# A change to a kernel

A Trainium2 kernel in raw Bass. Each change is traced through the code before it is run; then its result is given, and at the end why.

## The inputs

From the reference program:

~~~python
D_MODEL = 1024
BATCH = 1
SEQ = 256
DEPTH = 1
DEC_BATCH = 8
DEC_SEQ = 8
PAST_LEN = 2048
PAGE_SIZE = 128
D_CONF = D_MODEL
CONF_KERNEL = 31
D_SSM = D_MODEL
SSM_HEAD_DIM = 64
SSM_HEADS = D_SSM // SSM_HEAD_DIM
SSM_GROUPS = 2
SSM_HPG = SSM_HEADS // SSM_GROUPS
SSM_STATE = 128
SSM_CONV = 4
SSD_CHUNK = 128
XBC_DIM = D_SSM + 2 * SSM_GROUPS * SSM_STATE
D_MIX = D_CONF + D_SSM
IN_COLS = 2 * D_CONF + D_SSM + XBC_DIM + SSM_HEADS
MOE_GROUPS = 4
EXPERTS_PER_GROUP = 8
N_EXPERTS = MOE_GROUPS * EXPERTS_PER_GROUP
TOP_K_INNER = 2
D_EXPERT = D_MODEL // 2
EPS = 1e-6
kernel_name = 'hymba_conformer_ssd_hmoe_step'
~~~

The reference program's inputs, by name, type and shape:

~~~text
x_prompt: float32 [1, 256, 1024]
x_sample: float32 [8, 8, 1024]
state_conf_conv: float32 [1, 8, 30, 1024]
state_ssm_conv: float32 [1, 8, 3, 1536]
state_ssm: float32 [1, 8, 16, 64, 128]
ln_mix: float32 [1, 1024]
w_in: float32 [1, 1024, 4624]
conf_dw_w: float32 [1, 31, 1024]
conf_dw_b: float32 [1, 1024]
conf_ln_g: float32 [1, 1024]
conf_ln_b: float32 [1, 1024]
ssm_conv_w: float32 [1, 4, 1536]
ssm_conv_b: float32 [1, 1536]
ssm_dt_bias: float32 [1, 16]
ssm_a_log: float32 [1, 16]
ssm_d: float32 [1, 16]
ssm_norm_g: float32 [1, 1024]
w_out: float32 [1, 2048, 1024]
ln_ffn: float32 [1, 1024]
router_group_w: float32 [1, 1024, 4]
router_group_b: float32 [1, 4]
router_expert_w: float32 [1, 4, 1024, 8]
router_expert_b: float32 [1, 4, 8]
expert_w_gate: float32 [1, 32, 1024, 512]
expert_w_up: float32 [1, 32, 1024, 512]
expert_w_down: float32 [1, 32, 512, 1024]
ln_final: float32 [1024]
~~~

## The kernel

This version passes the check below. Parts that the changes do not touch are left out, as marked.

~~~python
from contextlib import ExitStack
import concourse.bass as bass
from concourse import mybir
ALU = mybir.AluOpType
ACT = mybir.ActivationFunctionType
AX = mybir.AxisListType
F32 = mybir.dt.float32
I32 = mybir.dt.int32
P = 128
D = 1024
KD = D // P
TP = 256
NB, TB = 8, 8
TS = NB * TB
T = TP + TS
TILES = [(0, 128), (128, 128), (256, 64)]
NC = D // P
# ... lines 18 to 20 left out
SH = SW - 1
H, HD, NS, G = 16, 64, 128, 2
XBC = D + 2 * G * NS
XC_N = XBC // P
C_UA, C_UB, C_Z, C_X, C_DT = 0, D, 2 * D, 3 * D, 3 * D + XBC
SEQ_W = HIST + TB
U_W = HIST + TP + NB * SEQ_W
XSEQ_W = SH + TB
X_W = SH + TP + NB * XSEQ_W
EPS = 1e-6
NE, EG, NG = 32, 8, 4
FE = 512
CAP = 64
# ... lines 34 to 36 left out
R = 6
UNIT = 4096
UNITS = ["ub0", "ua0", "ub1", "ua1", "x0", "x1", "x2", "z0", "z1", "o0", "o1", "o2", "o3"]
N_MIX = len(UNITS)
LATE = NE - 8
# ... lines 42 to 46 left out
EXPERT = expert_units()
E_AT = {unit: j for j, unit in enumerate(EXPERT)}
# ... lines 49 to 54 left out
        for c0 in (4 * half, 4 * half + 2):
# ... lines 56 to 112 left out
    for n, (name, _) in enumerate(JOBS):
# ... lines 114 to 131 left out
def moe_jobs():
    tokens = lambda i: [("tokens", (i, h), "xgt", 2 * i + h + 1) for h in range(2)]
    down = lambda i: [("down", 2 * i + j, "yo", 2 * i + j + 1) for j in range(2)]
# ... lines 135 to 146 left out
def build(nc, A, O):
    hn_dram = nc.dram_tensor("hn_scratch", (T, D), F32).ap()
    with ExitStack() as ctx:
# ... lines 150 to 152 left out
        def S(name):
            if name not in sems:
                sems[name] = ctx.enter_context(nc.semaphore("s_" + name))
            return sems[name]
        bank = [ctx.enter_context(nc.psum_tensor(f"bank{i}", [P, 512], F32)) for i in range(8)]
        ring = sb("ring", [P, R, UNIT])
        xv = sb("x_v_y", [P, 3 * D + 2 * NC * T])
        xtf, vy = xv[:, 0:3 * D], xv[:, 3 * D:]
        xt = xtf.rearrange("p (r d) -> p r d", r=3)
        ra = sb("region_a", [P, NC * U_W + KD * T])
        rb = sb("region_b", [P, XC_N * X_W])
        zz = sb("zz", [P, NC, T])
        xcx = sb("xcx", [P, XC_N * (T + SH + TS)])
# ... lines 166 to 170 left out
        zf, vf, xcf, yf = flat(zz), vy[:, 0:NC * T], xcx[:, 0:XC_N * T], vy[:, NC * T:]
        ident = sb("ident", [P, P])
        masks = sb("masks", [P, 5 * P])
        tri, later, before, ones = (masks[:, P * i:P * i + P] for i in range(4))
# ... lines 175 to 185 left out
        ssq = sb("ssq", [P, 8])
        rst = sb("rst", [P, 8])
# ... lines 188 to 192 left out
        u = ra[:, 0:NC * U_W].rearrange("p (c t) -> p c t", c=NC)
        u_seq = u[:, :, HIST + TP:].rearrange("p c (b w) -> p c b w", b=NB)
        ht = ra[:, NC * U_W:].rearrange("p (k t) -> p k t", k=KD)
        xb = rb[:, :].rearrange("p (c t) -> p c t", c=XC_N)
# ... lines 197 to 204 left out
        wdt = xtf[:, 2304:2304 + KD * H].rearrange("p (k h) -> p k h", k=KD)
        us_rows = xcf[0:HIST + TS, 0:D]
        dtr = yf[:, 0:T]
        xdt = [ring[:, 0, 2 * D:3 * D], rb[:, D:2 * D]]
        xdt2 = rb[:, 2 * D:2 * D + 512]
        bm = rb[:, 2560:3072].rearrange("p (b n) -> p b n", b=NB // 2)
        bt = [xtf[:, 2816:3072], rb[:, 3072:3328]]
        bt2 = rb[:, 3584:3712]
        cbm2 = rb[:, 3712:3776]
        cbm = [xsf[:, G * P * r:G * P * r + G * P].rearrange("p (g i) -> p g i", g=G) for r in range(2)]
        seg = [ra[:, H * P * r:H * P * r + H * P].rearrange("p (h i) -> p h i", h=H) for r in range(2)]
        seg2 = ra[:, 4096:4608].rearrange("p (h i) -> p h i", h=H // G)
        yob = ra[:, 4096:4608]
        h0t = [ra[:, D * i:D * i + D] for i in range(4)]
        smask = [ring[:, 5, H * P * r:H * P * r + H * P].rearrange("p (h i) -> p h i", h=H) for r in range(2)]
        smask2 = xtf[:, 2304:2816].rearrange("p (h i) -> p h i", h=H // G)
        xw = [ring[:, 4, D * r:D * r + D] for r in range(2)]
        xw2 = xtf[:, 2304:2816]
        cm = ring[:, 4, 2 * D:2 * D + G * 576].rearrange("p (g x) -> p g x", g=G)
        eb = ring[:, 0, 0:D].rearrange("p (c i) -> p c i", c=NC)
        hp = ring[:, 0, D:2 * D].rearrange("p (c n) -> p c n", c=NC)
        hpt = ring[:, 0, 2 * D:3 * D].rearrange("p (c n) -> p c n", c=NC)
        xcs = ring[:, 0, 3 * D + T:3 * D + T + 5 * P]
        lnr = ring[:, 0, 3 * D:3 * D + T]
        dtk2, dta2, eat, dte2 = (dt2[:, i, :] for i in range(4))
        ebd = sp[:, 0:2, :].rearrange("p a b -> p (a b)")[:, 0:TS].rearrange("p (c b) -> p c b", c=NC)
        h0 = [ring[:, (N_MIX + c // 4) % R, D * (c % 4):D * (c % 4) + D].rearrange("p (b n) -> p b n", b=NB)
              for c in range(NC)]
        vsq = yt
# ... lines 234 to 240 stand in the diff
        hidt_more = xcx[:, 4096:4352].rearrange("p (k s) -> p k s", k=4)
        own_half = [slice(CAP * b, CAP * b + CAP) for b in range(2)]
        sil = [ra[own_half[b], UNIT:UNIT + 512] for b in range(2)]
        hid = [ra[own_half[b], UNIT + 512:UNIT + 1024] for b in range(2)]
        yo = zf[:, D:2 * D]
        yo_more = [zf[0:CAP, 512:1024], zf[0:CAP, 2048:2560]]
        wr = zf[:, 2048:2048 + KD * 36].rearrange("p (k n) -> p k n", k=KD)
        rbias = zf[:, 2336:2372]
        gfin, gfin_few = ra[:, 0:D], ra[:, D:D + 512]
        y_rows, y_few, junk = (vy[:, D:3 * D].rearrange("p (r d) -> p r d", r=2), vy[:, 3 * D:3 * D + 512],
                               vy[:, 3 * D + 512:4 * D])
        at = [UNIT]
        def moe(n):
            at[0] += n
            assert at[0] <= NC * U_W + KD * T
            return ra[:, at[0] - n:at[0]]
# ... lines 257 to 261 left out
        og, sg4, t4 = (r3(moe(3 * NG)) for _ in range(3))
        le, o1, o2, s8, t8 = (r3(moe(3 * EG)) for _ in range(5))
        t32 = r3(moe(3 * NE))
        at[0] = UNIT + 1024
        cols = moe(3 * 16).rearrange("p (n r) -> p n r", r=3)
        val = moe(2 * 3 * 2 * NE).rearrange("p (o u c e) -> p o u c e", o=2, u=3, c=2)
        osel = zf[:, 0:2 * 3 * CAP].rearrange("p (o u s) -> p o u s", o=2, u=3)
        first = zf[:, 2048:2048 + 3 * P].rearrange("p (u s) -> p u s", u=3)
        first_off, first_at = (zf[:, 2048 + 3 * P + 6 * b:2048 + 3 * P + 6 * b + 6].rearrange("p (u j) -> p u j", u=3)
                               for b in range(2))
        slotno = moe(CAP)
# ... lines 273 to 277 left out
        pair_tok, pair_w = moe(NE // 2), moe(NE // 2)
        gcur = [moe(1).bitcast(I32) for _ in range(2)]
        mcount = moe(1).bitcast(I32)
        wait_word = moe(6)
# ... lines 282 to 287 stand in the diff
            return bank[M[kind, at] % 3]
        def job_free(pe, kind, at):
            n = M[kind, at]
            if n >= 3:
# ... lines 292 to 295 left out
        def toks(r):
            return slice(TILES[r][0], TILES[r][0] + TILES[r][1])
        def bc(ap, shape):
            return ap.to_broadcast(shape)
        def wait(eng, sem, value):
            if isinstance(value, int) and value <= 0:
                return
            eng.wait_ge(sem, value)
        def wait_apart(eng, sem, value):
            eng.wait_ge(S("ident"), 1)
            eng.wait_ge(sem, value)
# ... lines 307 to 313 left out
        def got(eng, *name):
            eng.wait_ge(filled, J[name] + 1)
# ... lines 316 to 319 left out
        def after_read(eng, *name):
            eng.wait_ge(*read_of(name))
        ring_in = [S(f"ring_in{s}") for s in range(R)]
        def landed(eng, unit):
            n = UNITS.index(unit)
# ... lines 325 to 341 stand in the diff
        w_in = A["w_in"][0].rearrange("(p k) c -> p k c", k=KD)
        w_out = A["w_out"][0].rearrange("(c p) n -> p c n", p=P)
        def expert_src(m, e):
            w = [A["expert_w_gate"], A["expert_w_up"], A["expert_w_down"]][m % 3]
            v = w[0, e] if isinstance(e, int) else w[0, bass.ds(e, 1)].rearrange("e a b -> (e a) b")
            return v.rearrange("(p k) f -> p (k f)", p=P)
        @block.sync
        def _(sp_):
            def load_x(r, sem):
                t0, n = TILES[r]
                src = A["x_prompt"][0, t0:t0 + n, :] if r < 2 else A["x_sample"].rearrange("b t d -> (b t) d")
                sp_.dma_start(xt[0:n, r, :], src).then_inc(sem, 16)
# ... lines 354 to 359 left out
            def slot_free(n):
                if n >= R:
                    old = UNITS[n - R]
                    if old == "o3":
                        sp_.wait_ge(filled, J[("outs",)] + 1)
                    elif old[0] == "o":
                        sp_.wait_ge(S("wo_used"), int(old[1]) + 1)
                    else:
                        sp_.wait_ge(filled, J[last[old]] + 1)
            def load_unit(n):
                kind, i = UNITS[n][:-1], int(UNITS[n][-1])
                if kind == "o":
                    dst, src = ring[:, n % R, :].rearrange("p (c n) -> p c n", c=4), w_out[:, 4 * i:4 * i + 4, :]
                else:
                    c0 = col[kind] + 512 * i
                    dst, src = ring[:, n % R, :].rearrange("p (k c) -> p k c", k=KD), w_in[:, :, c0:c0 + 512]
                if n == 0:
                    sp_.dma_start(dst[:, 0:KD // 2, :], src[:, 0:KD // 2, :]).then_inc(S("first_unit"), 16)
                    dst, src = dst[:, KD // 2:, :], src[:, KD // 2:, :]
                sp_.dma_start(dst, src).then_inc(ring_in[n % R], 16)
            n_o0 = UNITS.index("o0")
            for n in range(n_o0 + 1):
                slot_free(n)
                load_unit(n)
                if n == 1:
                    def ld(dst, src):
                        r0, n_rows = 0, dst.shape[0]
                        while r0 < n_rows:
                            n_ = next(m for m in (112, 16, 8, 4, 2, 1) if m <= n_rows - r0)
                            sp_.dma_start(dst[r0:r0 + n_, :], src[r0:r0 + n_, :]).then_inc(S("par_in"), 16)
# ... lines 390 to 393 left out
                        ld(pst[row:row + 1, :], A[name])
                    ld(sst[0:SW, :], A["ssm_conv_w"][0])
                    ld(sst[SW:SW + 1, :], A["ssm_conv_b"])
# ... lines 397 to 404 stand in the diff
                for c in range(4 * half, 4 * half + 4):
                    sp_.dma_start(h0[c], pair(A["state_ssm"], c)).then_inc(S(f"h0_in{half}"), 16)
            load_states(0)
# ... lines 408 to 422 left out
            load_expert(0)
            for c in range(NC):
                sp_.wait_ge(S("h0_new"), c + 1)
                sp_.dma_start(pair(O["new_ssm_sample"], c), h0[c]).then_inc(S(f"h0_out{c // 4}"), 16)
                if c == 1:
                    slot_free(N_MIX + 2)
                    load_expert(1)
                if c == 3:
                    sp_.wait_ge(S("h0_out0"), 64)
                    load_expert(2)
                if c == 4:
                    slot_free(N_MIX + 3)
                    load_expert(3)
            sp_.wait_ge(filled, J[("sts", NC - 1, 1)] + 1)
            load_x(2, S("x_again"))
# ... lines 438 to 457 stand in the diff
            sp_.wait_ge(S("gu_done"), 1)
            for j in (n_slot, n_slot + 1):
                load_half(j, 1, expert_in[j % n_slot])
            def place_free(j):
                m, e = EXPERT[j - n_slot]
                sp_.wait_ge(S("gu_done") if m < 2 else S("dn_done"), e + 1)
            for j in range(n_slot + 2, len(EXPERT)):
                m, e = EXPERT[j]
                if m == 2 or e < LATE:
                    place_free(j)
                    load_expert(j)
                elif m == 0:
                    for h in range(2):
                        for j_ in (j, j + 1):
                            if h == 0:
                                place_free(j_)
                            load_half(j_, h, S(f"late_half{e}") if h == 0 else expert_in[j_ % n_slot])
# ... lines 475 to 483 left out
            with sp_.If(over > CAP):
                sp_.wait_ge(S("dn_done"), NE)
                with sp_.Fori(0, MAXPASS - 1) as q:
                    with sp_.Fori(0, NE) as e:
                        sp_.wait_ge(S("sl_next"), q * NE + e + 1)
                        for m in range(3):
                            sp_.dma_start(ring[:, m, :], expert_src(m, e)).then_inc(S("sl_w"), 16)
# ... lines 491 to 501 left out
        def _(pool):
# ... lines 503 to 509 left out
            pool.memset(ssq[:, 7:8], EPS).then_inc(S("eps"), 1)
# ... lines 511 to 606 left out
            pool.dma_start(wr[:, :, 0:NG], A["router_group_w"][0].rearrange("(p k) n -> p k n", k=KD))\
                .then_inc(S("wr_in"), 16)
            for g in range(NG):
                pool.dma_start(wr[:, :, NG + EG * g:NG + EG * g + EG],
                               A["router_expert_w"][0, g].rearrange("(p k) n -> p k n", k=KD))\
# ... lines 612 to 616 left out
            pool.iota(slotno.rearrange("p (h j i) -> p h j i", h=2, i=2),
                      [[CAP // 2, 2], [1, CAP // 4], [CAP // 4, 2]], base=0,
                      channel_multiplier=0, allow_small_or_imprecise_dtypes=True)
            pool.iota(desc4, [[-1, NG]], base=NG, channel_multiplier=0, allow_small_or_imprecise_dtypes=True)
            pool.iota(desc8, [[-1, EG]], base=EG, channel_multiplier=0, allow_small_or_imprecise_dtypes=True)
            pool.iota(tokid, [[P, 3]], base=-int(BIG), channel_multiplier=1, allow_small_or_imprecise_dtypes=True)
            pool.iota(tokno, [[1, T]], base=0, channel_multiplier=0, allow_small_or_imprecise_dtypes=True)
# ... lines 624 to 631 stand in the diff
            for i in range(NE // 2):
                wait(pool, S("xg_T"), 2 * i)
                pool.indirect_dma_start(gat, None, hn_dram[:, :],
                                        bass.IndirectOffsetOnAxis(ap=gpair[:, i:i + 1], axis=0),
                                        bounds_check=T - 1, oob_is_err=False).then_inc(S("gath"), 16)
                if i == 0:
                    pool.memset(wait_word[:, 0:1], 0.0).then_inc(S("gath_begun"), 1)
# ... lines 639 to 641 left out
            with pool.If(over > CAP):
                pool.wait_ge(S("xg_T"), NE)
                pool.memset(gat[0:CAP, :], 0.0).then_inc(S("sl_next"), 1)
                with pool.Fori(0, MAXPASS - 1) as q:
                    pool.wait_ge(S("sl_idx"), q + 1)
                    carry_wait(2)
                    with pool.Fori(0, NE) as e:
# ... lines 649 to 652 left out
                        pool.indirect_dma_start(gat[0:CAP, :], None, hn_dram[:, :],
                                                bass.IndirectOffsetOnAxis(ap=gcur[0][0:CAP, 0:1], axis=0),
# ... lines 655 to 659 left out
        def _(pe):
            pe.wait_ge(S("ident"), 1)
            for r, (t0, n) in enumerate(TILES):
                pe.wait_ge(S("xn"), r + 1)
                for q in range(2):
                    pt = take(pe, "xt", r, q)
                    for k in range(4):
                        ins = pe.transpose(pt[:, P * k:P * k + n], xt[0:n, r, 4 * q + k:D:KD], ident[0:n, 0:n])
                    ins.then_inc(filled, 1)
            pe.wait_ge(*read_of(("xt", 2, 1)))
            def project(name, unit, c):
                pt = take(pe, *name)
                first = name == ("in", "b", 0)
                if first:
                    pe.wait_ge(S("first_unit"), 16)
                    w, m = ring[:, 0, :].rearrange("p (k c) -> p k c", k=KD)[:, :, 0:P], P
                else:
                    w, m = landed(pe, unit).rearrange("p (k c) -> p k c", k=KD)[:, :, P * c:P * c + P], P
                for k in range(KD):
                    if first and k == KD // 2:
# ... lines 680 to 899 left out
            for i in range(NB // 2):
                for b in STATE_ORDER[2 * i + 2:2 * i + 4]:
                    states_T(b)
                for g in range(G):
                    for j in range(2):
                        b = STATE_ORDER[2 * i + j]
                        after_read(pe, "h0T", b, g)
                        rows, c0 = TS * g + 32 * j, TS * b + 32 * j
# ... lines 908 to 927 left out
            def out_rows(c, r, q):
                w = landed(pe, f"o{c // 4}").rearrange("p (c n) -> p c n", c=4)[:, c % 4, 512 * q:512 * q + 512]
                mix = vv[:, c, toks(r)] if c < NC else yt[:, c - NC, toks(r)]
                dst = ob[2 * r + q][:, :] if r < 2 else ob[4][64 * q:64 * q + 64, :]
                return pe.matmul(dst, mix, w, start=c == 0, stop=c == 2 * NC - 1)
            for c in range(2 * NC - 4):
# ... lines 934 to 940 left out
                if c % 4 == 3:
                    ins.then_inc(S("wo_used"), 1)
# ... lines 943 to 960 left out
            def h2_T(r):
                n = TILES[r][1]
                pe.wait_ge(S("x2"), r + 1)
                for q in range(2):
                    pt = take(pe, "h2", r, q)
                    for k in range(4):
                        ins = pe.transpose(pt[:, P * k:P * k + n], xt[0:n, r, 4 * q + k:D:KD], ident[0:n, 0:n])
                    ins.then_inc(filled, 1)
            def logits(pt, r):
                t0, n = TILES[r]
                for k in range(KD):
                    if k % 4 == 0:
                        after_read(pe, "h2", r, k // 4)
                    ins = pe.matmul(pt[0:n, 36 * r:36 * r + 36], h2t[:, k, t0:t0 + n], wr[:, k, :],
                                    start=k == 0, stop=k == KD - 1)
# ... lines 976 to 989 left out
            def residual(r, halves=range(2)):
                n = TILES[r][1]
                pe.wait_ge(S("x2"), r + 1)
                for q in halves:
# ... lines 994 to 1000 stand in the diff
            def counts(m, r, to, n=1, **st):
                k = TILES[r][1]
                return pe.matmul(pt[:, NE * to:NE * (to + n)].rearrange("p (a e) -> p a e", e=NE), m[0:k, :],
                                 bc(aa[0:k, r:r + 1, :], [k, n, NE]), **st)
# ... lines 1005 to 1010 left out
            residual(2)
# ... lines 1012 to 1017 left out
            residual(1, [1]).then_inc(S("kept"), 1)
            def slot_values(pt):
                for n_, (r, w) in enumerate([(r, w) for r in range(3) for w in range(2)]):
                    n = TILES[r][1]
                    for h in range(2):
                        ins = pe.matmul(pt[CAP * h:CAP * h + CAP, 0:2 * NE], osel[0:n, w, r, :],
# ... lines 1024 to 1029 left out
            pe.wait_ge(free["act"], len([1 for _, who in JOBS if who == "act"]))
            def tokens_T(i, h):
                to = job_free(pe, "tokens", (i, h))
                for k in range(4):
                    ins = pe.transpose(to[:, P * k:P * k + P], gat[:, 4 * h + k:D:KD], ident[:, :])
                ins.then_inc(S("xg_T"), 1)
            def tokens_T_more():
                for k in range(KD):
                    ins = pe.transpose(b_t[:, CAP * k:CAP * k + CAP], gat[0:CAP, k:D:KD], ident[0:CAP, 0:CAP])
# ... lines 1039 to 1041 left out
            def gate_up(to, x, wg, wu, first=False, late=None):
                for k in range(KD):
                    st = dict(start=k == 0, stop=k == KD - 1)
                    if first and k == 4:
                        pe.wait_ge(S("xgt"), 2)
# ... lines 1047 to 1054 stand in the diff
            def hidden_T(i):
                to = job_free(pe, "hidden", i)
                pe.wait_ge(S("hid"), 2 * i + 2)
                for k in range(4):
                    ins = pe.transpose(to[:, P * k:P * k + P], hid_pair[:, k:FE:4], ident[:, :])
                ins.then_inc(S("hid_T"), 1)
            def hidden_T_more():
                for k in range(4):
                    ins = pe.transpose(b_t[:, CAP * k:CAP * k + CAP], hid[0][:, k:FE:4], ident[0:CAP, 0:CAP])
                return ins
            def down(to, x, wd):
# ... lines 1066 to 1078 stand in the diff
                w_down = expert_landed(pe, 2, e)
                pe.wait_ge(S("hidt"), e // 2 + 1)
                down(job_free(pe, "down", e), hidt[:, :, own_half[e % 2]], w_down).then_inc(S("dn_done"), 1)
            def to_tile(rows, of, r, q, end=False):
                t0, n = TILES[r]
                dst = acc[2 * r + q][:, :] if r < 2 else acc[4][TS * q:TS * q + TS, :]
                return pe.matmul(dst, rows[:, t0:t0 + n], of[q][0:rows.shape[0], :], start=False, stop=end)
# ... lines 1086 to 1091 left out
            def combine(i, part):
                if part == 0:
                    pe.wait_ge(S("places"), i + 1)
                    pe.wait_ge(S("yo"), 2 * i + 2)
                ins = to_tokens(back[i % 2], yo_of, (PARTS[:3], PARTS[3:5], PARTS[5:])[part])
                if part == 2:
# ... lines 1098 to 1102 left out
            for i in range(NE // 2):
                for e in (2 * i, 2 * i + 1):
                    if i and e % 2:
                        combine(i - 1, 0)
# ... lines 1107 to 1113 stand in the diff
                    gate_up(to, xgt[:, :, own_half[e % 2]], gate, up, first=e == 0,
                            late=e if e >= LATE else None).then_inc(S("gu_done"), 1)
                more = i + 1 < NE // 2
# ... lines 1117 to 1132 left out
            down_half(job_free(pe, "down", NE - 1), hidt[:, :, own_half[1]], w_down, 0).then_inc(S("dn_half"), 1)
            pe.wait_ge(S("hidt"), NE // 2)
            down_half(job_bank("hidden", NE // 2 - 1), hidt[:, :, own_half[1]], w_down, 1).then_inc(S("dn_done"), 1)
            with pe.If(over > CAP):
                pe.wait_ge(S("yo"), NE)
                with pe.Fori(0, MAXPASS - 1) as q:
                    pe.wait_ge(S("sl_osel"), q + 1)
                    slot_values(b_gu).then_inc(S("sl_slots"), 1)
                    wait_apart(pe, S("sl_idx"), q + 1)
                    with pe.Fori(0, NE) as e:
                        n = q * NE + e
                        pe.wait_ge(S("sl_g"), 16 * (n + 1))
                        carry_wait()
# ... lines 1146 to 1156 stand in the diff
            pe.wait_ge(S("yo"), NE - 1)
            pe.wait_ge(S("yo_half"), 1)
            for r in range(2):
# ... lines 1160 to 1166 left out
        def _(act):
            act.dma_start(lnmix[:, :], A["ln_mix"].rearrange("a (p k) -> (a p) k", k=KD)).then_inc(S("mix_in"), 16)
            act.wait_ge(S("eps"), 1)
            act.activation(rst[:, 7:8], ssq[:, 7:8], ACT.Sqrt)
            for r, (t0, n) in enumerate(TILES):
                act.wait_ge(S(f"x_in{r}"), 16)
                act.activation(yf[0:n, D:2 * D], xt[0:n, r, :], ACT.Square, accum_out=ssq[0:n, r:r + 1])\
                    .then_inc(S("sq"), 1)
                act.wait_ge(S("sq"), r + 1)
                act.activation(rst[:, r:r + 1], ssq[:, r:r + 1], ACT.Sqrt, scale=1.0 / D, bias=ssq[:, 7:8])\
                    .then_inc(S("rt"), 1)
            act.wait_ge(S("rinv_in"), 1)
            act.activation(xt[0:TS, 2, :], xt[0:TS, 2, :], ACT.Copy, scale=rst[0:TS, 5:6]).then_inc(S("xn"), 1)
            act.wait_ge(ring_in[0], 16)
            ld = lambda dst, src: act.dma_start(dst, src).then_inc(S("ssm_in"), 16)
# ... lines 1182 to 1186 left out
            ld(lnffn[:, :], A["ln_ffn"].rearrange("a (p k) -> (a p) k", k=KD))
            def glu_parts(c0):
                for c in (c0, c0 + 1):
# ... lines 1190 to 1192 left out
                for c in (c0, c0 + 1):
                    pt = got(act, "in", "a", c)
                    wait(act, S("glu"), c - 1)
                    act.activation(uac[c % 2], pt[:, 0:T], ACT.Copy).then_inc(free["act"], 1)
            act.wait_ge(filled, J[("xt", 2, 1)] + 1)
# ... lines 1198 to 1201 left out
            act.activation(par[:, :, :], v[:, :, N_SPAR:], ACT.Copy).then_inc(S("par"), 1)
            act.wait_ge(S("consts"), 1)
            def state_cols(v, c0, n):
                act.activation(spar[:, c0:c0 + n, :], v[:, :, 0:SW + 1], ACT.Copy)
# ... lines 1206 to 1237 left out
            for c in range(XC_N):
                pt = got(act, "in", "x", c)
                act.activation(xb[:, c, SH:SH + TP], pt[:, 0:TP], ACT.Copy)
                act.activation(xs[:, c, :], pt[:, TP - SH:T], ACT.Copy).then_inc(free["act"], 1)
                if c == 3:
# ... lines 1243 to 1245 left out
                    act.activation(sp[:, 1, :], sp[:, 0, :], ACT.Exp, scale=-1.0).then_inc(S("dt_exp"), 1)
# ... lines 1247 to 1264 left out
            def quarters(name, dst):
                act.activation(dst, got(act, name)[:, 0:T], ACT.Copy, scale=1.0 / 32).then_inc(free["act"], 1)
# ... lines 1267 to 1298 left out
            act.activation(vsq, vv[:, :, :], ACT.Square).then_inc(S("vsq"), 1)
            z_tile(6, ACT.Copy)
# ... lines 1301 to 1304 left out
            act.activation(lnr, got(act, "var")[:, 0:T], ACT.Sqrt, scale=1.0 / D, bias=ssq[:, 7:8])\
                .then_inc(free["act"], 1)
            z_tile(7, ACT.Copy)
            for q in range(2):
                act.activation(yt[:, 4 * q:4 * q + 4, toks(0)], c4(got(act, "yd", 0, q)), ACT.Copy)\
                    .then_inc(free["act"], 1)
            for q in range(2):
                act.activation(hp[:, 4 * q:4 * q + 4, :], c4(got(act, "st", 0, q)), ACT.Copy).then_inc(free["act"], 1)
# ... lines 1313 to 1321 left out
            for q in range(2):
                act.activation(hpt[:, 4 * q:4 * q + 4, :], c4(got(act, "hpT", q)), ACT.Copy).then_inc(free["act"], 1)
# ... lines 1324 to 1326 left out
            def v_silu(c):
                act.activation(vv[:, c, :], vv[:, c, :], ACT.Silu, scale=par[:, c, R_LNG:R_LNG + 1],
# ... lines 1329 to 1331 left out
            for c, b in enumerate(STATE_ORDER):
# ... lines 1333 to 1335 left out
                act.activation(h0t[c % 4][:, 0:512], pt[:, :], ACT.Copy).then_inc(free["act"], 1)
# ... lines 1337 to 1339 left out
            act.activation(sq, yt[:, :, :], ACT.Square).then_inc(S("ysq"), 1)
            quarters("rms4", rs[:, 0, :])
            quarters("rms14", rs[:, 1, :])
            for g, name in enumerate(("rms", "rms1")):
                pt = got(act, name)
                act.activation(rs[:, g, :], pt[:, 0:T], ACT.Sqrt, scale=1.0 / (D // G), bias=ssq[:, 7:8])\
                    .then_inc(free["act"], 1)
            def square2(r):
                n = TILES[r][1]
                act.wait_ge(S("x2"), r + 1)
                act.activation(zf[0:n, 0:D], xt[0:n, r, :], ACT.Square, accum_out=ssq[0:n, r:r + 1])\
                    .then_inc(S("sq2"), 1)
                act.wait_ge(S("sq2"), r + 1)
                act.activation(rst[:, r:r + 1], ssq[:, r:r + 1], ACT.Sqrt, scale=1.0 / D, bias=ssq[:, 7:8])\
                    .then_inc(S("rt2"), 1)
# ... lines 1355 to 1367 stand in the diff
            act.activation(cols[:, M_E, :], cols[:, M_D, :], ACT.Exp).then_inc(S("e_exp"), 1)
            def silu(e):
                b = e % 2
                act.wait_ge(S("gu_done"), e + 1)
                wait(act, S("hid"), e - 1)
                act.activation(sil[b], job_bank("gate", e)[0:CAP, :], ACT.Silu).then_inc(S("sil"), 1)
            def rows_back(e):
                act.wait_ge(S("dn_done"), e + 1)
                pt = job_bank("down", e)
                for q in range(2):
                    ins = act.activation(yo[own_half[e % 2], 512 * q:512 * q + 512],
                                         pt[CAP * q:CAP * q + CAP, :], ACT.Copy)
                ins.then_inc(S("yo"), 1)
            for i in range(NE // 2):
# ... lines 1382 to 1385 left out
                act.activation(hidt, job_bank("hidden", i)[:, :].rearrange("p (k s) -> p k s", k=4), ACT.Copy)\
# ... lines 1387 to 1391 left out
            with act.If(over > CAP):
                with act.Fori(0, MAXPASS - 1) as q:
                    with act.Fori(0, NE) as e:
                        n = q * NE + e
                        act.wait_ge(S("sl_gu"), n + 1)
                        act.activation(sil[0], b_gu[0:CAP, :], ACT.Silu).then_inc(S("sl_sil"), 1)
                        act.wait_ge(S("sl_hT"), n + 1)
                        act.activation(hidt_more, b_t[:, 0:4 * CAP].rearrange("p (k s) -> p k s", k=4), ACT.Copy)\
                            .then_inc(S("sl_hidt"), 1)
            act.activation(ssq[:, 6:7], ssq[:, 7:8], ACT.Sqrt)
            def square3(m, i, to):
                act.wait_ge(S("summed"), i + 1)
                act.activation(junk, acc[m][:, :], ACT.Square, accum_out=to).then_inc(S("sq3"), 1)
                act.wait_ge(S("sq3"), i + 1)
            def part(to, of, rows):
                act.activation(to, of, ACT.Identity, scale=1.0 / D, bias=ssq[rows, 7:8]).then_inc(S("part3"), 1)
            def root(to, of, rest, n):
                act.wait_ge(S("part3"), n)
                act.activation(to, of, ACT.Sqrt, scale=1.0 / D, bias=rest).then_inc(S("rt3"), 1)
            square3(0, 0, ssq[:, 0:1])
            part(rst[:, 7:8], ssq[:, 0:1], slice(0, P))
            square3(2, 1, ssq[:, 1:2])
            part(ssq[:, 5:6], ssq[:, 1:2], slice(0, P))
            square3(1, 2, ssq[:, 3:4])
# ... lines 1416 to 1428 left out
        def _(dve):
# ... lines 1430 to 1455 left out
            dve.reciprocal(rst[:, 5:6], rst[:, 2:3]).then_inc(S("rinv_in"), 1)
# ... lines 1457 to 1459 left out
            def conv(src, dst, w, bias_row, taps, chunks, ready, sem, step, between=None):
                n = 0
                for c0 in range(0, chunks, 2):
# ... lines 1463 to 1465 left out
                    for k in range(taps):
                        for c in (c0, c0 + 1):
                            v, acc = src[:, c, k:k + TP], bank[6 + c % 2][:, 0:TP]
                            o = acc if k < taps - 1 else dst[:, c, 0:TP]
                            if k == 0:
                                wait(dve, sem, c - 1)
                                ins = dve.tensor_scalar(o, v, w[:, c, 0:1], w[:, c, bias_row:bias_row + 1],
                                                        ALU.mult, ALU.add)
                            else:
                                dve.wait_ge(step, n if k == taps - 1 and c > c0 else n - 1)
# ... lines 1476 to 1479 left out
                            else:
                                ins.then_inc(sem, 1)
# ... lines 1482 to 1643 left out
            def inverse(r):
                dve.wait_ge(S("rt2"), r + 1)
                dve.reciprocal(rst[:, 3 + r:4 + r], rst[:, r:r + 1]).then_inc(S("rinv"), 1)
# ... lines 1647 to 1702 left out
            tt_(first.rearrange("p u (j s) -> p u j s", j=2), bc(slotno.unsqueeze(1).unsqueeze(1), [P, 3, 2, CAP]),
                bc(first_at.unsqueeze(3), [P, 3, 2, CAP]), ALU.is_equal).then_inc(S("first"), 1)
# ... lines 1705 to 1717 left out
            tt_(val[:, :, :, 1, :], ee, bc(cols[:, M_W1:M_W2 + 1, :].unsqueeze(3), [P, 2, 3, NE]), ALU.mult)
            after_read(dve, "rank")
            link(dve.tensor_reduce(places_of, tee, AX.X, ALU.add))
# ... lines 1721 to 1726 stand in the diff
            after_read(dve, "first")
            link(dve.tensor_reduce(cols[:, M_T, 0:1], cnt, AX.X, ALU.max))
            dve.tensor_copy(mcount, cols[:, M_T, 0:1]).then_inc(S("count_ready"), 1)
# ... lines 1730 to 1733 left out
            def pair_values(pt):
                for j in range(2):
                    rows = slice(CAP * j, CAP * j + CAP)
# ... lines 1737 to 1739 left out
            def pair_indices(pt):
                for j in range(2):
                    rows = slice(CAP * j, CAP * j + CAP)
# ... lines 1743 to 1752 left out
            def tokens_more():
                return tt_(xgt_more, b_t[:, :].rearrange("p (k s) -> p k s", k=KD),
                           bc(lnffn[:, :].unsqueeze(2), [P, KD, CAP]), ALU.mult)
# ... lines 1756 to 1759 left out
            for i in range(NE // 2):
                wait(dve, S("hid_T"), i)
                for e in (2 * i, 2 * i + 1):
                    dve.wait_ge(S("sil"), e + 1)
                    tt_(hid[e % 2], sil[e % 2], job_bank("gate", e)[CAP:P, :], ALU.mult).then_inc(S("hid"), 1)
# ... lines 1765 to 1770 left out
            def half_back(pt, q):
                for h in range(2):
                    ins = dve.tensor_copy(yo[own_half[1], 512 * q + 256 * h:512 * q + 256 * h + 256],
                                          pt[CAP * h:CAP * h + CAP, 0:256])
# ... lines 1775 to 1782 left out
            half_back(job_bank("down", NE - 1), 0).then_inc(S("yo_half"), 1)
# ... lines 1784 to 1786 left out
            with dve.If(over > CAP):
                dve.wait_ge(S("added"), NE // 2 - 1)
                with dve.Fori(0, MAXPASS - 1) as q:
                    dve.wait_ge(S("sl_next"), q * NE + 1)
                    dve.tensor_scalar(places_of, places_of, -float(CAP), None, ALU.add).then_inc(S("sl_own"), 1)
# ... lines 1792 to 1794 left out
                    slot_indices(b_gu).then_inc(S("sl_idx"), 1)
                    wait_apart(dve, S("sl_idx"), q + 1)
                    with dve.Fori(0, NE) as e:
# ... lines 1798 to 1801 left out
                        tt_(hid[0], sil[0], b_gu[CAP:P, :], ALU.mult).then_inc(S("sl_hid"), 1)
                        places(0, gtok[:, bass.ds(e, 1)], wsl[:, bass.ds(e, 1)]).then_inc(S("sl_places"), 1)
                        dve.wait_ge(S("sl_places"), n + 1)
                        dve.wait_ge(S("sl_dn"), n + 1)
# ... lines 1806 to 1811 left out
            def scaled(dst, m, r, gain):
                stt(dst, acc[m][:, :], rst[:, 3 + r:4 + r], gain, ALU.mult, ALU.mult).then_inc(S("y_final"), 1)
# ... lines 1814 to 1833 left out
    arrays, ins, outs = {}, {}, {}
# ... lines 1835 to 1837 left out
        ins[name] = nc.dram_tensor(f"in_{name}", a.shape, mybir.dt.from_np(a.dtype), kind="ExternalInput").ap()
# ... lines 1839 to 1843 left out
~~~

## The check

Each version is built for the chip and then run in the instruction-level simulator with its race detector on. The run must end, and the outputs must be finite and agree with the reference within bounds. A version can fail by a data race, a semaphore race, a deadlock, NaN or inf, wrong values, a read of memory that it has not written, or a refusal by the build. The simulator fills memory that was never written with NaN and refuses most reads of bytes that still belong to an earlier tile.

## Change 1, to the kernel above

~~~diff
--- before.py
+++ after.py
@@ -234,7 +234,6 @@
         rs = ra[:, 0:2 * T].rearrange("p (g t) -> p g t", g=G)
         sq = rb[:, 0:NC * T].rearrange("p (c t) -> p c t", c=NC)
         h2t = ra[:, 0:KD * T].rearrange("p (k t) -> p k t", k=KD)
-        hn = vy[:, 0:3 * D].rearrange("p (r d) -> p r d", r=3)
         xgt = zf[:, 0:D].rearrange("p (k s) -> p k s", k=KD)
         xgt_more = zf[:, 0:512].rearrange("p (k s) -> p k s", k=KD)
         hidt = xcx[:, 4096:4608].rearrange("p (k s) -> p k s", k=4)
@@ -282,6 +281,7 @@
         tokno = moe(T)
         back = [masks[:, T * b:T * b + T] for b in range(2)]
         gat = moe(D)
+        hn = [zf[:, 0:D], zf[:, D:2 * D], gat]
         hid_pair = ra[:, UNIT + 512:UNIT + 1024]
         b_gu, b_t, b_dn = bank[0], bank[1], bank[2]
         def job_bank(kind, at):
@@ -325,17 +325,38 @@
             eng.wait_ge(ring_in[n % R], 16 * (n // R + 1))
             return ring[:, n % R, :]
         mix_slot = [ring[:, (N_MIX + m) % R, :] for m in range(R)]
-        e_slot = [xcx[:, 0:UNIT], mix_slot[2], mix_slot[0], mix_slot[3], rb[:, 0:UNIT], mix_slot[1], mix_slot[4],
-                  mix_slot[5], ra[:, 0:UNIT], vy[:, D:D + UNIT], xv[:, 0:UNIT]]
+        x_at, v_at, y_at = (lambda c0, n, o=o: xv[:, o + FE * c0:o + FE * (c0 + n)] for o in (0, 3 * D, 3 * D + NC * T))
+        ra_at = lambda c0, n: ra[:, FE * c0:FE * (c0 + n)]
+        whole = lambda t: [(t, 0, KD)]
+        e_slot = [whole(t) for t in (xcx[:, 0:UNIT], mix_slot[2], mix_slot[0], mix_slot[3], rb[:, 0:UNIT], mix_slot[1],
+                                     mix_slot[4])]
+        e_slot += [[(v_at(0, 5), 0, 5), (ra_at(5, 3), 5, 8)], whole(mix_slot[5]),
+                   [(y_at(0, 5), 0, 5), (ra_at(0, 3), 5, 8)], [(ra_at(3, 2), 0, 2), (x_at(0, 6), 2, 8)]]
         n_slot = len(e_slot)
         expert_in = [S(f"expert_in{s}") for s in range(n_slot)]
+        def pieces(j, a=0, b=KD):
+            return [(t[:, FE * (max(a, c0) - c0):FE * (min(b, c1) - c0)], max(a, c0), min(b, c1))
+                    for t, c0, c1 in e_slot[j % n_slot] if max(a, c0) < min(b, c1)]
+        def chunk_of(slot, c, c0=0, n=FE):
+            t, first_c, _ = next(part for part in slot if part[1] <= c < part[2])
+            return t[:, FE * (c - first_c) + c0:FE * (c - first_c) + c0 + n]
+        def own_parts(j):
+            m, e = EXPERT[j]
+            if j == n_slot - 1:
+                return [(0, 2), (2, 4), (4, KD)]
+            if j in (n_slot, n_slot + 1) or (m < 2 and e >= LATE):
+                return [(KD // 2, KD)]
+            return [(0, KD)]
+        landed_at = {}
+        for j in range(len(EXPERT)):
+            landed_at[j] = landed_at.get(j - n_slot, 0) + sum(len(pieces(j, a, b)) for a, b in own_parts(j))
+        def half_pieces(e):
+            return sum(len(pieces(E_AT[m, e], 0, KD // 2)) for m in range(2))
         def expert_landed(eng, m, e):
             j = E_AT[m, e]
-            if j == n_slot - 2:
-                eng.wait_ge(S("tenth_half"), 16)
             if j in (n_slot, n_slot + 1):
                 eng.wait_ge(S("first_halves"), 32)
-            eng.wait_ge(expert_in[j % n_slot], 16 * (j // n_slot + 1))
+            eng.wait_ge(expert_in[j % n_slot], 16 * landed_at[j])
             return e_slot[j % n_slot]
         ctx.enter_context(nc.allow_non_contiguous_dma(reason="small parameters and state rows"))
         block = ctx.enter_context(nc.Block())
@@ -397,8 +418,11 @@
                     ld(sstate, A["state_ssm_conv"][0].rearrange("b t c -> (b t) c"))
                     for h in range(2):
                         ld(cstate[h], A["state_conf_conv"][0, 4 * h:4 * h + 4].rearrange("b t c -> (b t) c"))
+            def load_part(j, a, b, sem):
+                for dst, c0, c1 in pieces(j, a, b):
+                    sp_.dma_start(dst, expert_src(*EXPERT[j])[:, FE * c0:FE * c1]).then_inc(sem, 16)
             def load_expert(j):
-                sp_.dma_start(e_slot[j % n_slot], expert_src(*EXPERT[j])).then_inc(expert_in[j % n_slot], 16)
+                load_part(j, 0, KD, expert_in[j % n_slot])
             pair = lambda t, c: t[0, :, 2 * c:2 * c + 2].rearrange("b h p n -> (h p) b n")
             def load_states(half):
                 slot_free(N_MIX + half)
@@ -438,20 +462,23 @@
             load_expert(4)
             sp_.wait_ge(S("h0_out1"), 64)
             load_expert(5)
-            for m in range(4, R):
-                slot_free(N_MIX + m)
-                load_expert(m + 2)
+            slot_free(N_MIX + 4)
+            load_expert(6)
+            sp_.wait_ge(S("wo_used"), 2)
+            load_expert(7)
+            slot_free(N_MIX + 5)
+            load_expert(8)
+            load_part(9, 0, 5, expert_in[9])
             sp_.wait_ge(filled, J[("lg2",)] + 1)
-            load_expert(n_slot - 3)
+            load_part(9, 5, KD, expert_in[9])
+            load_part(10, 0, 2, expert_in[10])
+            sp_.wait_ge(S("hn_out"), 48)
+            sp_.wait_ge(S("kept0"), 1)
+            load_part(10, 2, 4, expert_in[10])
+            sp_.wait_ge(S("kept"), 1)
+            load_part(10, 4, KD, expert_in[10])
             def load_half(j, h, sem):
-                part = slice(UNIT // 2 * h, UNIT // 2 * h + UNIT // 2)
-                sp_.dma_start(e_slot[j % n_slot][:, part], expert_src(*EXPERT[j])[:, part]).then_inc(sem, 16)
-            sp_.wait_ge(S("hn_out"), 48)
-            load_half(n_slot - 2, 0, S("tenth_half"))
-            sp_.wait_ge(S("gath_begun"), 1)
-            load_half(n_slot - 2, 1, expert_in[n_slot - 2])
-            sp_.wait_ge(S("kept"), 1)
-            load_expert(n_slot - 1)
+                load_part(j, KD // 2 * h, KD // 2 * h + KD // 2, sem)
             sp_.wait_ge(S("gu_half"), 1)
             for j in (n_slot, n_slot + 1):
                 load_half(j, 0, S("first_halves"))
@@ -624,8 +651,8 @@
             pool.memset(halfrow, 0.0)
             pool.memset(gidx, int(BIG)).then_inc(S("rconst"), 1)
             pool.wait_ge(filled, J[("outs",)] + 1)
+            pool.wait_ge(S("hn_out"), 48)
             link(pool.memset(gat, 0.0))
-            pool.wait_ge(S("hn_out"), 48)
             pool.wait_ge(S("idx"), 1)
             def carry_wait(w):
                 pool.tensor_tensor(wait_word[:, w:w + 1], halfrow, halfrow, ALU.add)
@@ -994,7 +1021,7 @@
                     dst = acc[2 * r + q][:, :] if r < 2 else acc[4][TS * q:TS * q + TS, :]
                     ins = pe.matmul(dst, ident[0:n, 0:n], xt[0:n, r, 512 * q:512 * q + 512], start=True, stop=False)
                 return ins
-            residual(0)
+            residual(0).then_inc(S("kept0"), 1)
             residual(1, [0])
             pe.wait_ge(S("chosen"), 1)
             pt = take(pe, "rank")
@@ -1047,8 +1074,8 @@
                     if late is not None and k == 4:
                         expert_landed(pe, 0, late)
                         expert_landed(pe, 1, late)
-                    pe.matmul(to[0:CAP, :], x[:, k, :], wg[:, FE * k:FE * k + FE], **st)
-                    ins = pe.matmul(to[CAP:P, :], x[:, k, :], wu[:, FE * k:FE * k + FE], **st)
+                    pe.matmul(to[0:CAP, :], x[:, k, :], chunk_of(wg, k), **st)
+                    ins = pe.matmul(to[CAP:P, :], x[:, k, :], chunk_of(wu, k), **st)
                     if first and k == 3:
                         ins.then_inc(S("gu_half"), 1)
                 return ins
@@ -1066,13 +1093,12 @@
                 for k in range(4):
                     for q in range(2):
                         ins = pe.matmul(to[CAP * q:CAP * q + CAP, :], x[:, k, :],
-                                        wd[:, D * k + 512 * q:D * k + 512 * q + 512], start=k == 0, stop=k == 3)
+                                        chunk_of(wd, 2 * k + q), start=k == 0, stop=k == 3)
                 return ins
             def down_half(to, x, wd, q):
                 for k in range(4):
                     for h in range(2):
-                        c0 = D * k + 512 * q + 256 * h
-                        ins = pe.matmul(to[CAP * h:CAP * h + CAP, 0:256], x[:, k, :], wd[:, c0:c0 + 256],
+                        ins = pe.matmul(to[CAP * h:CAP * h + CAP, 0:256], x[:, k, :], chunk_of(wd, 2 * k + q, 256 * h, 256),
                                         start=k == 0, stop=k == 3)
                 return ins
             def expert_down(e):
@@ -1107,7 +1133,7 @@
                     if e < LATE:
                         gate, up = expert_landed(pe, 0, e), expert_landed(pe, 1, e)
                     else:
-                        pe.wait_ge(S(f"late_half{e}"), 32)
+                        pe.wait_ge(S(f"late_half{e}"), 16 * half_pieces(e))
                         gate, up = (e_slot[E_AT[m, e] % n_slot] for m in range(2))
                     to = job_free(pe, "gate", e)
                     pe.wait_ge(S("xgt"), 2 * i + 2 if e else 1)
@@ -1146,11 +1172,11 @@
                         tokens_T_more().then_inc(S("sl_xT"), 1)
                         pe.wait_ge(S("sl_x"), n + 1)
                         pe.wait_ge(S("sl_w"), 48 * (n + 1))
-                        gate_up(b_gu, xgt_more, ring[:, 0, :], ring[:, 1, :]).then_inc(S("sl_gu"), 1)
+                        gate_up(b_gu, xgt_more, whole(ring[:, 0, :]), whole(ring[:, 1, :])).then_inc(S("sl_gu"), 1)
                         wait_apart(pe, S("sl_hid"), n + 1)
                         hidden_T_more().then_inc(S("sl_hT"), 1)
                         pe.wait_ge(S("sl_hidt"), n + 1)
-                        down(b_dn, hidt_more, ring[:, 2, :]).then_inc(S("sl_dn"), 1)
+                        down(b_dn, hidt_more, whole(ring[:, 2, :])).then_inc(S("sl_dn"), 1)
                         wait_apart(pe, S("sl_y"), n + 1)
                         to_tokens(back[0][0:CAP, :], yo_more).then_inc(S("sl_back"), 1)
             pe.wait_ge(S("places"), NE // 2)
@@ -1355,13 +1381,13 @@
             def normed(r):
                 n = TILES[r][1]
                 act.wait_ge(S("rinv"), r + 1)
-                act.activation(hn[0:n, r, :], xt[0:n, r, :], ACT.Copy, scale=rst[0:n, 3 + r:4 + r])\
+                act.activation(hn[r][0:n, :], xt[0:n, r, :], ACT.Copy, scale=rst[0:n, 3 + r:4 + r])\
                     .then_inc(S("hn"), 1)
             for r, (t0, n) in enumerate(TILES):
                 square2(r)
                 normed(r)
                 act.wait_ge(S("hn"), r + 1)
-                act.dma_start(hn_dram[t0:t0 + n, :], hn[0:n, r, :]).then_inc(S("hn_out"), 16)
+                act.dma_start(hn_dram[t0:t0 + n, :], hn[r][0:n, :]).then_inc(S("hn_out"), 16)
             act.wait_ge(S("g_in"), 1)
             act.activation(sg4[:, :, :], sg4[:, :, :], ACT.Exp).then_inc(S("g_exp"), 1)
             act.wait_ge(S("e_in"), 1)
@@ -1721,6 +1747,7 @@
             def slot_select():
                 return tt_(osel.rearrange("p o u s -> p (o u) s"), bc(slotno.unsqueeze(1), [P, 6, CAP]),
                            bc(places_of.rearrange("p n r -> p (n r)").unsqueeze(2), [P, 6, CAP]), ALU.is_equal)
+            dve.wait_ge(S("hn_out"), 48)
             slot_select().then_inc(S("osel"), 1)
             dve.wait_ge(S("idx"), 1)
             dve.sem_inc(free["dve"], 1)
~~~

### Trace

1. Hunks in order.
 - `hn` leaves `vy[:, 0:3 * D]`; it becomes `[zf[:, 0:D], zf[:, D:2 * D], gat]`.
 - `e_slot` becomes lists of pieces over `xcx`, `ring`, `rb`, `xv` and `ra`. `expert_landed` waits on `16 * landed_at[j]`.
 - `load_part` issues one DMA per piece.
 - aside, Sync: units 7 to 10 load behind other waits. The waits on `tenth_half` and `gath_begun` go, and `kept0` is new.
 - Pool: the `gat` memset now follows `hn_out` 48.
 - PE: `residual(0)` increments `kept0`. `gate_up`, `down` and `down_half` use `chunk_of`. `late_half` waits scale with the pieces, and the overflow calls wrap their operands in `whole`.
 - ACT: `normed` and the store to `hn_dram` use `hn[r]`.
 - DVE: waits for `hn_out` 48 before `slot_select`.

2. Sizes. NC*T = 8*320 = 2560, so `xv` has 3072 + 5120 = 8192 columns: x at 0..3072, v at 3072..5632, y at 5632..8192. `v_at(0, 5)` and `y_at(0, 5)` are 2560 columns each, exactly v and y. `x_at(0, 6)` is 3072, exactly x. U_W = 30 + 256 + 8*38 = 590, so `ra` holds 4720 + 2560 = 7280. The `ra` pieces are 2560..4096 (unit 7), 0..1536 (unit 9) and 1536..2560 (unit 10). They are disjoint, and all lie below UNIT = 4096, where `moe` begins. The chunk sums are 5+3, 5+3 and 2+6, each KD = 8. The geometry closes.

3. Is `chunk_of` right? For unit 10, c = 3 picks the part `(x, 2, 8)`: offset 512*(3-2) = 512 in x. The load of (2, 4) writes `t[:, 0:1024]` from source columns 1024..2048, so chunk 3 is at x 512..1024. They agree. In `down`, the old column D*k + 512*q equals 512*(2k+q), which is chunk 2k+q. `down_half` adds 256*h inside that chunk. No operand straddles two pieces. Closed.

4. Do the DMA counts match?
 - Unit 7: `load_expert(7)` makes 2 pieces, and `landed_at[7]` = 2, so the wait is 32.
 - Unit 9: (0,5) and (5,8), two DMAs; `own_parts` gives (0,8), two pieces; 32.
 - Unit 10: (0,2), (2,4), (4,8), three DMAs; 48.
 - Units 11 and 12 lie in slots 0 and 1, both whole. Each first half adds 16 to `first_halves`, total 32. Each second half adds 16, so `landed_at` = 2.
 - A late gate unit in slot 9: half 0 is one piece (0..4), half 1 is (4,5) and (5,8), two. In slot 10, half 0 is two pieces. `half_pieces(e)` and `landed_at` use the same `pieces` function.
 
 Every wait is for the full total of a slot's generation. The Trainium skill's page DMA: Bandwidth & Descriptors warns that an intermediate total does not show which bytes landed; no such total is waited on here. Closed.

5. May unit 7 overwrite v and `ra` 2560..4096? The sync queue first passes `slot_free(17)`, whose old unit is `o2`, so `wo_used` >= 3. `wo_used` rises at c = 3, 7 and 11. v is read as `vv[:, c, toks(r)]` for c < 8, and PE matmuls complete in program order by the skill's tensor page. `h0t` reaches ra 4096, but its PE consumers come before `out_rows` in the PE program. `h2t` stops at 2560. No conflict is printed; left-out users of `ra` cannot be checked.

6. May units 8 to 10 overwrite their places? `slot_free(18)` waits for `filled` at `("outs",)`, the same condition that releases `o3`; y chunks 4..7 are read together with `o3`, and chunks 0..3 with `o2`. `ra` 0..2560 waits for `lg2`, as the old `ra` slot did for `h2t`. x row 0 waits for `hn_out` 48 (ACT has read `xt`) and for `kept0` (PE has read row 0). Rows 1 and 2 wait for `kept`, incremented after `residual(0)`, `residual(1, [0])`, `residual(2)` and `residual(1, [1])`. Is there a cycle? `kept0` needs only `x2` >= 1 plus the earlier PE work, and nothing printed on PE before it waits for units 9 or 10. Closed.

7. Who else uses the new `hn` places? `gat` is written by `normed(2)` on 64 partitions and stored; the pool memset now waits for all 48 of `hn_out`, so the zero fill cannot hit the store. `osel = zf[:, 0:384]` is written by `slot_select` behind the added `dve.wait_ge(S("hn_out"), 48)`. `wr` begins at zf 2048, beyond 2*D. `yo` and `xgt` come later, after the gathers, which follow Pool's own `hn_out` wait. These close.

8. A user of `zf[:, 0:D]` remains: `square2`. Its printed body is `act.wait_ge(S("x2"), r + 1)` and then `act.activation(zf[0:n, 0:D], xt[0:n, r, :], ACT.Square, accum_out=ssq[0:n, r:r + 1])`. It stores the discarded squares in exactly the columns that are now `hn[0]`. With the old `hn` in `vy` the two were apart. Does the order protect the first tile?
 - r = 0: `square2(0)` fills zf 0..1024. `normed(0)` overwrites it with the normalised rows and increments `hn` to 1. ACT waits for that and issues `act.dma_start(hn_dram[0:128, :], hn[0][0:128, :])`, with `hn_out` rising to 16 on completion.
 - r = 1: `square2(1)` waits for `x2` >= 2, then writes zf[0:128, 0:1024].
 
 Between that issue and that write ACT has no wait on `hn_out`; the loop is printed whole.

9. Could something else order it? Issuing a DMA on ACT's queue does not finish it: the skill's DMA page says that the ordering an author has is the completion semaphore, with a fixed cost of about 2 µs. `x2` marks residual tiles ready. The printed consumers of `hn_out` are sync, Pool and DVE at 48, a value that needs the store of r = 2 and so cannot precede `square2(1)`. The lines that increment `x2` are left out. But a wait on the store of tile 0 there would have had no purpose while `hn` lay in `vy`, and the diff adds none. The store reads zf 0..1024 on 128 partitions while ACT writes the same bytes, unordered.

10. r = 2 repeats it: `square2(2)` writes zf[0:64, 0:1024], again without an `hn_out` wait. `hn[1]` in zf 1024..2048 and `hn[2]` in `gat` are not touched by `square2`, so only tile 0 is exposed. The consequence could also be squares in `hn_dram` rows 0..127, wrong expert inputs; but the unordered pair is itself a fault, whichever side arrives first.

11. End of kernel: `y_rows`, `junk` and `gfin` share places with units 7, 9 and 10. `square3` waits for `summed`, while the `gfin` load conditions are left out; nothing printed shows a fault.

12. Weighing: counts, chunk addresses and slot releases hold as far as printed. The scratch output of `square2(1)` against the in-flight store of `hn[0]` is unordered on every schedule, and it comes before any expert work. The forecast is a data race on `zf[:, 0:D]`.

Verdict before the run: it fails with a data race (chance of passing: 5 in 100).

### Result

The version failed with a data race.

~~~text
RaceCondition: Single-core race (core 0)
WRITE(zz) without proper synchronization with prior op READ(zz) that updates s_hn_out to 16, but this WRITE only waited on s_hn_out >= 0. The prior op is SDMA packets on HWDGE queue of Activation (qActDynamicHW) engines 0,1,2,3,4,5,6,7,8,9,10,11,12,13,14,15 (#21 on engine 0).
Prior Instruction I-3907 : ACT DMACopy wait:S[s_hn]>=1 out=[dt.float32@hn_scratch_set:[[1024, 128], [1, 1024]]] in=[dt.float32@zz_set:[[2560, 128], [1, 1024]]] queue=qActDynamicHW mode=Copy oob_is_err=True cce_op=AluOpType.bypass single_packet=False ant_dge_precooked=True  update:S[s_hn_out]+=16
Current Instruction I-3909 : ACT Activation wait:S[s_x2]>=2 out=[dt.float32@zz_set:[[2560, 128], [1, 1024]], dt.float32@ssq_set+1:[[8, 128], [1, 1]]] in=[dt.float32@x_v_y_set+1024:[[8192, 128], [1, 1024]], 0, 1, 0] func=ActivationFunctionType.Square  update:S[s_sq2]++1
~~~

## Trying a fix

Step 8 found it: I-3909 is `square2(1)` (`s_x2` >= 2) writing `zf[0:n, 0:D]`; I-3907 is the store still reading `hn[0]` there, with `s_hn_out` unwaited (>= 0). Sending the discarded squares to `hn[r]` also cures `square2(2)`, without a wait.

~~~diff
--- before.py
+++ after.py
@@ -1374,5 +1374,5 @@
                 n = TILES[r][1]
                 act.wait_ge(S("x2"), r + 1)
-                act.activation(zf[0:n, 0:D], xt[0:n, r, :], ACT.Square, accum_out=ssq[0:n, r:r + 1])\
+                act.activation(hn[r][0:n, :], xt[0:n, r, :], ACT.Square, accum_out=ssq[0:n, r:r + 1])\
                     .then_inc(S("sq2"), 1)
                 act.wait_ge(S("sq2"), r + 1)
~~~

Each tile's squares now fall where `normed(r)` later writes, after the chain `sq2`, `rt2`, `rinv`, so no store in flight reads them. `hn[1]` and `gat` are written somewhat earlier, but behind the same `x2` count. No semaphore total changes. The remaining risk is a second fault that the early stop hid, likely in left-out users of `ra` or `zf`, such as the `gfin` load. Chance of passing: 77 in 100.

The patched version passed the check.

The run confirms that sending the squares to `hn[r]` clears the race and that no second fault follows in the simulator; the patched version was not run on a chip. The patch cures the fault and adds no wait, gives up no part of the change, and leaves every store free to overlap the next tile's squares. A wait in `square2` for `hn_out` at `16 * r` would also order it, at the price of that overlap.

## Why change 1 failed

The rule comes from the Trainium skill's page DMA: Bandwidth & Descriptors: only the full completion increment shows that a DMA has finished, and issuing it on ACT's queue does not. Before the change the same `square2` line was safe because `hn` lay in `vy`, apart from `zf`.

A chip can be harmed too: nothing holds ACT back until the store has read its bytes, so squares could reach `hn_dram` rows 0 to 127 (not run).

The trace in hindsight. Step 8 decided it. One false step: step 11 says `y_rows`, `junk` and `gfin` "share places with units 7, 9 and 10". Unit 10 is `ra` 1536..2560 plus x; `gfin` is `ra` 0..1024, and `y_rows` and `junk` lie in `vy`, so only units 7 and 9 are shared.

Step 9 rested on left-out `x2` lines; the message settles them, finding no `hn_out` order. Steps 5 and 11 left unseen users of `ra` and the `gfin` load open; the patched version keeps those placements and passes, which settles them for the simulator alone. The repeat at tile 2 in step 10 is absent from the patched version, where `square2(2)` writes `gat`.

To carry over. When a buffer that a DMA stores from moves onto other memory, list every instruction that writes that memory, discarded outputs included, and check that each later write is ordered after the store's reads, as by a wait for the store's full completion increment, either its own wait or one earlier in a chain of waits that leads to it.
